# A change to a kernel

A Trainium2 kernel in raw Bass. Each change is traced through the code before it is run; then its result is given, and at the end why.

## The inputs

From the reference program:

~~~python
D_MODEL = 2048
BATCH = 1
SEQ = 256
DEPTH = 1
CHUNK = 64
MIX_WIDTH = D_MODEL
RET_HEADS = 4
RET_DIM = MIX_WIDTH // 2 // RET_HEADS
RET_WIDTH = RET_HEADS * RET_DIM
ATT_Q_HEADS = 16
ATT_KV_HEADS = 2
ATT_GROUP = ATT_Q_HEADS // ATT_KV_HEADS
ATT_DIM = (MIX_WIDTH - RET_WIDTH) // ATT_Q_HEADS
ATT_WIDTH = ATT_Q_HEADS * ATT_DIM
ATT_KV_WIDTH = ATT_KV_HEADS * ATT_DIM
WINDOW = 128
WINDOW_CHUNKS = WINDOW // CHUNK
D_FF = 5632
CONV_WIDTH = 3
RET_ROT_BASE = 10000.0
EPS = 1e-6
IN_WIDTH = 4 * RET_WIDTH + ATT_WIDTH + 2 * ATT_KV_WIDTH
N_MOD = 6
kernel_name = "hybrid_retention_swa_convglu_adaln"
_drawn_inputs = setup_inputs
def setup_inputs(seed: int = 0) -> dict:
    key = jax.random.key(seed)
    ks = jax.random.split(key, 20)
    f32 = jnp.float32
    n = lambda k, shape, s: jax.random.normal(k, shape, f32) * s
    return {
        "x": n(ks[0], (BATCH, SEQ, D_MODEL), 1.0),
        "c": n(ks[1], (BATCH, D_MODEL), 1.0),
        "w_ada": n(ks[2], (DEPTH, D_MODEL, N_MOD * D_MODEL), 0.5 * D_MODEL ** -0.5),
        "b_ada": n(ks[3], (DEPTH, N_MOD * D_MODEL), 0.02),
        "g_mix": 1.0 + n(ks[4], (DEPTH, D_MODEL), 0.05),
        "w_in": n(ks[5], (DEPTH, D_MODEL, IN_WIDTH), D_MODEL ** -0.5),
        "b_in": n(ks[6], (DEPTH, IN_WIDTH), 0.02),
        "sinks": n(ks[7], (DEPTH, ATT_Q_HEADS), 1.0),
        "w_out": n(ks[8], (DEPTH, MIX_WIDTH, D_MODEL), MIX_WIDTH ** -0.5),
        "g_ffn": 1.0 + n(ks[9], (DEPTH, D_MODEL), 0.05),
        "w_up": n(ks[10], (DEPTH, D_MODEL, 2 * D_FF), D_MODEL ** -0.5),
        "w_conv": n(ks[11], (DEPTH, CONV_WIDTH, D_FF), CONV_WIDTH ** -0.5),
        "b_conv": n(ks[12], (DEPTH, D_FF), 0.02),
        "w_down": n(ks[13], (DEPTH, D_FF, D_MODEL), D_FF ** -0.5),
        "w_final_ada": n(ks[14], (D_MODEL, 2 * D_MODEL), 0.5 * D_MODEL ** -0.5),
        "b_final_ada": n(ks[15], (2 * D_MODEL,), 0.02),
        "g_final": 1.0 + n(ks[16], (D_MODEL,), 0.05),
    }
def setup_inputs(seed=0):
    import zlib
    import numpy as np
    out = dict(_drawn_inputs(seed))
    spreads = {}
    factors = {'g_mix': 4.289, 'b_in': 6.597, 'sinks': 8.0, 'g_ffn': 3.695, 'b_conv': 8.0}
    for name, (base, spread) in spreads.items():
        noise = np.random.default_rng([zlib.crc32(name.encode()), seed]).standard_normal(out[name].shape)
        drawn = base * np.exp(spread * noise) if base else spread * noise
        out[name] = __import__('jax').numpy.asarray(drawn.astype(out[name].dtype))
    for name, factor in factors.items():
        out[name] = (out[name] * factor).astype(out[name].dtype)
    return out
~~~

## The kernel

This version passes the check below. Parts that the changes do not touch are left out, as marked.

~~~python
from contextlib import ExitStack
import numpy as np
import concourse.bass as bass
from concourse import mybir
F32 = mybir.dt.float32
F32R = mybir.dt.float32r
ALU = mybir.AluOpType
ACT = mybir.ActivationFunctionType
P = 128
D, S, FF = 2048, 256, 5632
CHUNK = 64
KT = D // P
TT = S // P
RH, RD = 4, 256
AH, AKV, AD = 16, 2, 64
FT = FF // P
EPS = 1e-6
GW = 1024
RING = 4
# ... lines 20 to 23 left out
AK_STEPS = [12, 13, 14, 19]
# ... lines 25 to 27 left out
STEP_DN = STEP_UP + UG * KT
# ... lines 29 to 31 left out
JOB_SH2, JOB_SC2, JOB_GT1, JOB_GT2, JOB_FSC, JOB_FSH = 4, 6, 8, 10, 12, 14
JOBS = 16
def build(nc, x, c, w_ada, b_ada, g_mix, w_in, b_in, sinks, w_out, g_ffn, w_up, w_conv, b_conv,
          w_down, w_final_ada, b_final_ada, g_final, rot, decay, masks, eye, out):
    ctx = ExitStack()
    with ctx:
        def sb(name, shape, dt=F32):
            return ctx.enter_context(nc.sbuf_tensor(name, shape, dt))
        def sem(name):
            return ctx.enter_context(nc.semaphore(name))
        raw = sb("raw", [P, RING, 2 * GW])
        whi = sb("whi", [P, RING, GW], F32R)
        wlo = sb("wlo", [P, RING, GW], F32R)
        hhi = sb("hhi", [P, KT, S], F32R)
        hlo = sb("hlo", [P, KT, S], F32R)
        ada_raw = sb("ada_raw", [P, RING, GW])
        acc = sb("acc", [P, 4, GW])
        xb = sb("xb", [P, TT, D])
        gate = sb("gate", [P, D])
        arena = sb("arena", [P, 12288])
# ... lines 52 to 57 stand in the diff
        rqk_col = sb("rqk_col", [P, 2, 8])
        mod_col = sb("mod_col", [P, 4, KT])
        sink_b = sb("sink_b", [P, AH])
        ssq = sb("ssq", [P, 16])
        rstd = sb("rstd", [P, 8])
        smx = sb("smx", [P, 6, 16])
        aqT = arena[:, 0:2048].rearrange("p (i s) -> p i s", s=S)
        k2 = arena[:, 2048:2560].rearrange("p (i s) -> p i s", s=S)
        av = arena[:, 2560:2816].rearrange("p (t d) -> p t d", d=P)
        cs = arena[:, 2816:3328].rearrange("p (i s) -> p i s", s=S)
        p0 = arena[:, 3328:4352].rearrange("p (h k) -> p h k", k=P)
        p1 = arena[:, 4352:6400].rearrange("p (h k) -> p h k", k=S)
        dec = arena[:, 3328:4864].rearrange("p (h k) -> p h k", k=384)
        sT = arena[:, 4864:6400].rearrange("p (h k) -> p h k", k=384)
        rows = arena[:, 3328:3328 + 4 * 256].rearrange("p (i n) -> p i n", n=256)
        qT = arena[:, 6400:8448].rearrange("p (h e s) -> p h e s", e=2, s=S)
# ... lines 74 to 87 left out
        g_fin = acc[:, 2:4, :].rearrange("p a n -> p (a n)")
        res1_tmp, res2_tmp = (a.rearrange("p i s -> p (i s)") for a in (mod_tmp, glu_tmp[:, 0:2, :]))
        ps = ctx.enter_context(nc.psum_tensor("ps", [P, 8, 512], F32))
        x_in = sem("x_in")
        rows_in = sem("rows_in")
        const_in = sem("const_in")
        late_in = sem("late_in")
        cact_in = sem("cact_in")
        x_again = sem("x_again")
        dec_in = sem("dec_in")
        gfin_in = sem("gfin_in")
        stored = sem("stored")
        raw_in = [sem(f"raw_in{i}") for i in range(RING)]
        ada_in = [sem(f"ada_in{i}") for i in range(2 * RING)]
        bias_in = sem("bias_in")
        hi_ready = sem("hi_ready")
        lo_ready = sem("lo_ready")
        step_done = sem("step_done")
# ... lines 106 to 111 stand in the diff
        ones_ready = sem("ones_ready")
        ssq_ready = sem("ssq_ready")
        xn_ready = sem("xn_ready")
        xt_ps = sem("xt_ps")
        xt_even = sem("xt_even")
        xt_odd = sem("xt_odd")
        cols_ps = sem("cols_ps")
        cols_ready = sem("cols_ready")
        tmp_ready = sem("tmp_ready")
        hhi_ready = sem("hhi_ready")
        hlo_ready = sem("hlo_ready")
        aq_ready = sem("aq_ready")
        k2_ready = sem("k2_ready")
        vt_ps = sem("vt_ps")
        av_ready = sem("av_ready")
        rq_raw = sem("rq_raw")
# ... lines 128 to 160 left out
        glu_silu = sem("glu_silu")
        glu_done = sem("glu_done")
        x2_part = sem("x2_part")
        x2_ssq = sem("x2_ssq")
        fsc_ps = sem("fsc_ps")
        fin_scale = sem("fin_scale")
        x_scaled = sem("x_scaled")
        fsh_ps = sem("fsh_ps")
        y_ready = sem("y_ready")
        dve_link = sem("dve_link")
        block = ctx.enter_context(nc.Block())
        def raw_slot(step):
            return step // 2 % RING
        def raw_of(step):
            return raw[:, raw_slot(step), step % 2 * GW:(step % 2 + 1) * GW]
        def raw_value(step):
# ... lines 177 to 183 stand in the diff
            return ada_raw[:, slot, :] if slot < RING else ada_more[slot - RING]
        def ada_value(job, k):
            return 16 * (2 * job + k // 8 + 1) if job < JOB_SH2 else 16 * (4 * job - 8 + k // RING + 1)
        def x_bank(b):
            return (0, 1, 2, 3, 4, 7, 0, 1)[b]
        def acc_of(job):
# ... lines 190 to 197 stand in the diff
            def load(chunk, src, k=2):
                if chunk >= RING:
                    sp.wait_ge(lo_ready, 2 * (chunk - RING + 1))
                sp.dma_start(raw[:, chunk % RING, :].rearrange("p (k n) -> p k n", k=k), src)\
                    .then_inc(raw_in[chunk % RING], 16)
            xin = x[0].rearrange("(t p) n -> p t n", p=P)
            for t in range(TT):
                sp.dma_start(xb[:, t, :], xin[:, t, :]).then_inc(x_in, 16)
            sp.dma_start(ident[:, :], eye[:, :]).then_inc(rows_in, 16)
            sp.dma_start(rows[0:KT, 0, 0:P], g_mix[0].rearrange("(k p) -> k p", p=P)).then_inc(rows_in, 16)
            sp.dma_start(rows[KT:2 * KT, 0, 0:P], g_ffn[0].rearrange("(k p) -> k p", p=P)).then_inc(rows_in, 16)
            for j in range(2):
                sp.dma_start(rows[FT * j:FT * (j + 1), 1, 0:P],
                             w_conv[0, j].rearrange("(k p) -> k p", p=P)).then_inc(rows_in, 16)
            sp.dma_start(rows[0:FT, 2, 0:P], w_conv[0, 2].rearrange("(k p) -> k p", p=P)).then_inc(rows_in, 16)
            sp.dma_start(rows[FT:2 * FT, 2, 0:P], b_conv[0].rearrange("(k p) -> k p", p=P)).then_inc(rows_in, 16)
# ... lines 214 to 217 left out
            def load_step(step, src, k):
                if step % 2 == 0:
                    sp.wait_ge(lo_ready, step - 2 * RING + 2)
                sp.dma_start(raw_of(step).rearrange("p (k n) -> p k n", k=k), src).then_inc(raw_in[raw_slot(step)], 16)
            for i in range(6):
                sp.wait_ge(ada_in[3], 16 * (i + 1))
# ... lines 224 to 226 left out
            sp.wait_ge(ada_in[7], 16 * 2 * JOB_SH2)
# ... lines 228 to 237 left out
            for col in (COL_RQ, COL_RK, COL_RV, COL_RG):
                if col == COL_RK:
                    sp.dma_start(cs, rot[:, :, :]).then_inc(late_in, 16)
                    sp.dma_start(gate[:, :], b_in[0:1, COL_RV:COL_AQ].broadcast_to([P, D])).then_inc(late_in, 16)
                for i in range(8):
                    k = (2 * i + 8) % KT if col == COL_RG else 2 * i
                    load(chunk, w_in_k[:, k:k + 2, col:col + GW])
# ... lines 245 to 252 left out
            with sp.Fori(0, UG) as g:
                with sp.Fori(0, 2) as half:
                    for i in range(4):
                        sp.wait_ge(lo_ready, g * KT + half * LOOP + (STEP_UP - LOOP + 2 * (i + 1)))
                        slot = raw_slot(STEP_UP + 2 * i)
                        for j in range(2):
                            sp.dma_start(raw[:, slot:slot + 1, j * GW:(j + 1) * GW].rearrange("p a (b n) -> p a b n", b=2),
                                         w_up_k[:, bass.ds(half * LOOP + (2 * i + j), 1), :, bass.ds(g * 512, 512)])\
                                .then_inc(raw_in[slot], 16)
            w_dn_k = w_down[0].rearrange("(k p) n -> p k n", p=P)
            def down_turn(turn, k0, group, slots):
                for n, i in enumerate(slots):
                    sp.wait_ge(lo_ready, turn * LOOP + (STEP_DN - LOOP + 2 * (i + 1)))
                    slot = raw_slot(STEP_DN + 2 * i)
                    sp.dma_start(raw[:, slot, :].rearrange("p (k n) -> p k n", k=2),
                                 w_dn_k[:, bass.ds(k0 + 2 * n, 2), group * GW:(group + 1) * GW])\
                        .then_inc(raw_in[slot], 16)
# ... lines 270 to 276 left out
            sp.dma_start(g_fin, g_final.rearrange("(a n) -> a n", a=1).broadcast_to([P, D])).then_inc(gfin_in, 16)
# ... lines 278 to 286 left out
        def _(pool):
            ada_k = w_ada[0].rearrange("(p k) n -> p k n", k=KT)
            ada_2k = w_ada[0, :, 0:2 * D].rearrange("(p k) (s n) -> p k s n", k=KT, s=2)
            fin_k = w_final_ada.rearrange("(p k) n -> p k n", k=KT)
            def column(job):
                if job < JOB_SH2:
                    return job * 512
                part = {JOB_SH2: 3 * D, JOB_SC2: 4 * D, JOB_GT1: 2 * D, JOB_GT2: 5 * D, JOB_FSC: D, JOB_FSH: 0}
                return part[job - job % 2] + (job % 2) * GW
            def start_acc(job):
                a, col = acc[:, acc_of(job), :], column(job)
                before = [j for j in range(job) if acc_of(j) == acc_of(job)]
                if before and before[-1] < JOB_GT1:
                    pool.wait_ge(ada_red, before[-1] + 1)
                elif before:
                    pool.wait_ge(gt_ps, 2 * (before[-1] - JOB_GT1 + 1))
# ... lines 303 to 310 stand in the diff
                    pool.dma_start(a[0:1, :], b_final_ada[col:col + GW].rearrange("(a n) -> a n", a=1)).then_inc(bias_in, 16)
            def load_unit(job, k, slot):
                col, dst = column(job), ada_of_slot(slot).rearrange("p (a n) -> p a n", a=1)
                if job < JOB_SH2:
                    src = ada_2k[:, bass.ds(k, 1), :, col:col + 512]
                    dst = dst.rearrange("p a (s n) -> p a s n", s=2)
                else:
                    src = (ada_k if job < JOB_FSC else fin_k)[:, bass.ds(k, 1), col:col + GW]
# ... lines 319 to 340 stand in the diff
                if job in (0, JOB_SH2):
                    (four_units if job else eight_units)(job, 0)
                if job in early:
                    next_acc(job)
                if job == 0:
                    eight_units(0, 1)
                elif job < JOB_SH2:
                    with pool.Fori(0, 2) as turn:
                        eight_units(job, turn)
                else:
                    with pool.Fori(1 if job == JOB_SH2 else 0, KT // RING) as turn:
                        four_units(job, turn)
                if job not in early and job < JOBS - 1:
                    next_acc(job)
        @block.scalar
        def _(act):
            def hi(step):
# ... lines 358 to 360 left out
                nc.scalar.activation(whi[:, step % RING, :], raw_of(step), ACT.Copy).then_inc(hi_ready, 1)
            def hi_turn(i, step0, steps):
                if i % 2 == 0:
                    act.wait_ge(raw_in[raw_slot(step0 + i)], steps * (4 if step0 < STEP_DN else 2) + raw_value(step0 + i))
                act.wait_ge(step_done, steps + (step0 + i - RING + 1))
                nc.scalar.activation(whi[:, i % RING, :], raw_of(step0 + i),
                                     ACT.Copy).then_inc(hi_ready, 1)
            def hi_group(step0, start=0, stop=KT):
                for step in range(step0 + start, step0 + stop):
                    hi(step)
            def modulate(k, kind, src, tmp_base, h_base):
                if k >= 2:
                    act.wait_ge(hlo_ready, h_base + k - 1)
                nc.scalar.activation(mod_tmp[:, k % 2, :], src, ACT.Identity, scale=mod_col[:, kind, k:k + 1],
                                     bias=mod_col[:, kind + 1, k:k + 1]).then_inc(tmp_ready, 1)
                act.wait_ge(tmp_ready, tmp_base + k + 1)
                nc.scalar.activation(hhi[:, k, :], mod_tmp[:, k % 2, :], ACT.Copy).then_inc(hhi_ready, 1)
            def root(n, width):
                act.wait_ge(var_ready, n)
                nc.scalar.activation(rstd[:, 0:width], rstd[:, 0:width], ACT.Sqrt).then_inc(rstd_ready, 1)
# ... lines 381 to 386 stand in the diff
                if t:
                    act.wait_ge(ssq_ready, t)
                nc.scalar.activation(sink, xb[:, t, :], ACT.Square, accum_out=ssq[:, t:t + 1]).then_inc(ssq_ready, 1)
            root(1, TT)
            for b in range(0, 8, 2):
                act.wait_ge(xt_ps, b + 1)
                nc.scalar.activation(xT[:, 2 * b:2 * b + 2, :].rearrange("p k s -> p (k s)"), ps[:, x_bank(b), :],
                                     ACT.Copy).then_inc(xt_even, 1)
            act.wait_ge(xt_odd, 4)
            act.wait_ge(xt_even, 4)
            for job in range(4):
                hi_group(4 * job, 0, 4 if job < 3 else 1)
                act.wait_ge(mod_ready, job + 1)
                for k in range(4 * job, 4 * job + 4):
                    modulate(k, 0, xT[:, k, :], 0, 0)
                    if k in (13, 15):
# ... lines 403 to 415 left out
            def key_heads():
                act.wait_ge(step_done, STEP_RQ)
                for head in range(AKV):
                    src = slice(AD * head, AD * (head + 1))
                    for half in range(2):
                        nc.scalar.activation(k2[AD * half:AD * (half + 1), head, :], ps[src, 4, 0:S], ACT.Identity,
                                             bias=conv_col2[src, 2 * FT + 8:2 * FT + 9]).then_inc(k2_ready, 1)
# ... lines 423 to 432 left out
            def att_tile(n):
                act.wait_ge(pt_used, 2 * n + 2)
                nc.scalar.activation(aqT[:, n, :], ps[:, 2 + n % 2, 0:S], ACT.Copy).then_inc(att_ready, 1)
            def probs_out(batch, h):
# ... lines 437 to 440 left out
                nc.scalar.activation(pT[:, h % 2, :], ps[:, h % 2, 0:320], ACT.Copy).then_inc(pt_done, 1)
# ... lines 442 to 449 left out
            def mix_hi(b):
                act.wait_ge(mixt_ps, b + 1)
                nc.scalar.activation(hhi[:, 2 * b:2 * b + 2, :].rearrange("p k s -> p (k s)"), ps[:, 4 + b, :],
                                     ACT.Copy).then_inc(hhi_ready, 1)
            for p in range(STEP_WO0 - STEP_RQ):
# ... lines 455 to 457 left out
                elif p == 2:
                    key_heads()
                elif p in (12, 13):
                    exps(0, p - 12)
                elif p == 18:
                    retention_in(STEP_RK, qT, 0, rq_raw)
                elif p == 34:
# ... lines 465 to 476 left out
                if 59 <= p < 63:
                    i = p - 59
                    act.wait_ge(att_ready, 2 * i + 2)
                    nc.scalar.activation(hhi[:, 8 + 2 * i:10 + 2 * i, :], aqT[:, 2 * i:2 * i + 2, :], ACT.Copy)\
                        .then_inc(hhi_ready, 1)
            for i in range(KT):
# ... lines 483 to 485 left out
                elif i == 4:
# ... lines 487 to 490 left out
                elif i in (8, 9):
# ... lines 492 to 495 left out
            def gate_out(n, blocks, bank0):
                for i, b in enumerate(blocks):
                    act.wait_ge(gt_ps, n + i + 1)
                    nc.scalar.activation(gate[:, b * 512:(b + 1) * 512], ps[:, bank0 + i, :], ACT.Copy).then_inc(gt_ready, 1)
# ... lines 500 to 507 left out
            for i in range(KT):
# ... lines 509 to 511 left out
                elif i in (6, 8, 10, 12):
                    squares((i - 6) // 2, x1_part, x1_ssq, sink)
                elif i == 15:
# ... lines 515 to 520 left out
            for b in range(4):
                cb = slice(b * 512, (b + 1) * 512)
                nc.scalar.activation(xn[:, 1, cb], xb[:, 1, cb], ACT.Copy, scale=rstd[:, 1:2]).then_inc(xn2_act, 1)
# ... lines 524 to 528 left out
            def glu_linear(slot, tile, src):
                nc.scalar.activation(slot, src, ACT.Identity, scale=conv_col2[:, bass.ds(tile, 1)],
                                     bias=conv_col2[:, bass.ds(tile + FT, 1)]).then_inc(glu_lin, 1)
            def glu_act(slot, tile):
                act.wait_ge(glu_conv, tile * 2 + 2)
                nc.scalar.activation(slot, slot, ACT.Silu).then_inc(glu_silu, 1)
# ... lines 535 to 545 left out
            def down_turn(turn, tile0, tile_of=None):
                for i in range(LOOP):
                    hi_turn(i, STEP_DN, turn * LOOP)
                    tile = tile0 + i if tile_of is None else tile_of(i)
                    nc.scalar.activation(hhi[:, i, :], actT[:, bass.ds(tile * S, S)], ACT.Copy).then_inc(hhi_ready, 1)
# ... lines 551 to 573 left out
        @block.vector
        def _(dve):
            links = [0]
            def link(ins):
                links[0] += 1
                ins.then_inc(dve_link, 1)
                dve.wait_ge(dve_link, links[0])
            def lo(step):
                dve.wait_ge(hi_ready, step + 1)
                nc.vector.tensor_tensor(wlo[:, step % RING, :], raw_of(step), whi[:, step % RING, :],
                                        ALU.subtract).then_inc(lo_ready, 1)
            def lo_turn(i, step0, steps):
                dve.wait_ge(hi_ready, steps + (step0 + i + 1))
                nc.vector.tensor_tensor(wlo[:, i % RING, :], raw_of(step0 + i),
                                        whi[:, i % RING, :], ALU.subtract).then_inc(lo_ready, 1)
            def ada_row(a, w, c_col):
# ... lines 590 to 617 stand in the diff
                    else:
                        ins = nc.vector.scalar_tensor_tensor(dst, src, 1.0, g_col[:, kind // 2, k:k + count],
                                                             ALU.add, ALU.mult)
                    if kind == parts[-1][0]:
                        ins.then_inc(mod_ready, 1)
                    else:
                        link(ins)
            def h_lo(k, base):
                dve.wait_ge(hhi_ready, base + k + 1)
                return nc.vector.tensor_tensor(hlo[:, k, :], mod_tmp[:, k % 2, :], hhi[:, k, :],
                                               ALU.subtract).then_inc(hlo_ready, 1)
# ... lines 629 to 663 stand in the diff
                h_lo(4 * job, 0)
                for i in range(4):
                    if i < 3:
                        h_lo(4 * job + i + 1, 0)
                    if job < 3:
# ... lines 669 to 680 stand in the diff
                lo(AQ_STEPS[12] + i)
                if i:
                    unit(i - 1)
            def values_out():
                dve.wait_ge(const_in, 16 * 2)
                dve.wait_ge(vt_ps, 1)
                nc.vector.tensor_copy(av.rearrange("p t d -> p (t d)"), ps[:, 3, 0:2 * P]).then_inc(av_ready, 1)
            def rotate(dst, raw_done, n, i):
                ev, od = dst[:, :, 0, :], dst[:, :, 1, :]
                cos, sin = (cs[:, j:j + 1, :].broadcast_to([P, RH, S]) for j in range(2))
                if i == 0:
                    dve.wait_ge(raw_done, 2 * RH)
                    dve.wait_ge(late_in, 16 * 2)
                    if n:
                        dve.wait_ge(rot_done, n)
                    ins = nc.vector.tensor_tensor(rot_tmp[:, 0], od, sin, ALU.mult)
                elif i == 1:
                    ins = nc.vector.tensor_tensor(rot_tmp[:, 1], ev, sin, ALU.mult)
                elif i == 2:
                    dve.wait_ge(rot_done, n + 2)
                    ins = nc.vector.tensor_tensor(ev, ev, cos, ALU.mult)
                elif i == 3:
                    ins = nc.vector.tensor_tensor(od, od, cos, ALU.mult)
                elif i == 4:
                    dve.wait_ge(rot_done, n + 3)
                    ins = nc.vector.tensor_tensor(ev, ev, rot_tmp[:, 0], ALU.subtract)
                else:
                    dve.wait_ge(rot_done, n + 4)
                    ins = nc.vector.tensor_tensor(od, od, rot_tmp[:, 1], ALU.add)
                ins.then_inc(rot_done, 1)
            def scores_out(batch, i):
# ... lines 712 to 714 left out
                nc.vector.tensor_tensor_reduce(pt[:, i // 2, :], ps[:, i % 4, 0:(1 + t) * P], mk, 1.0, -3e38,
                                               ALU.add, ALU.max, smx[:, 0, i:i + 1]).then_inc(sc_done, 1)
# ... lines 717 to 724 left out
            def normalise(batch, part):
                if part == 0:
                    dve.wait_ge(exp_done, 16 * batch + 16)
                    dve.wait_ge(esink, batch + 1)
                    link(nc.vector.tensor_tensor(smx[:, 5, :], smx[:, 3, :], smx[:, 4, :], ALU.add))
# ... lines 730 to 742 left out
            for p in range(STEP_WO0 - STEP_RQ):
# ... lines 744 to 751 left out
                elif 14 <= p < 18:
                    normalise(0, p - 14)
                elif 20 <= p < 26:
                    rotate(qT, rq_raw, 0, p - 20)
                elif 28 <= p < 34:
# ... lines 757 to 760 left out
                elif 37 <= p < 41:
                    normalise(1, p - 37)
                elif 41 <= p < 47:
                    rotate(kT, rk_raw, 6, p - 41)
                elif p == 48:
# ... lines 766 to 768 left out
                elif p in (50, 51):
# ... lines 770 to 772 left out
                    for b in range(2):
                        nc.vector.tensor_tensor(v_sb[:, t, b * 512:(b + 1) * 512], ps[:, 4 + 2 * t + b, :],
                                                gate[:, b * 512:(b + 1) * 512], ALU.add).then_inc(v_ready, 1)
                elif p in (55, 57, 59, 61):
# ... lines 777 to 785 left out
            for i in range(KT):
                lo(STEP_WO0 + i)
                if i == 2:
                    dve.wait_ge(step_done, STEP_WO0)
                    for n in range(4):
                        t, b = n // 2, n % 2
                        nc.vector.tensor_tensor(g_sb[:, t, b * 512:(b + 1) * 512], ps[:, n, :],
                                                gate[:, GW + b * 512:GW + (b + 1) * 512], ALU.add).then_inc(g_raw, 1)
                elif i == 3:
                    dve.wait_ge(o_ssq, 8)
                    rstd_of(rstd[:, 0:8], ssq[:, 0:8], RD)
                elif i in (5, 6):
# ... lines 798 to 804 left out
                elif i in (9, 10):
# ... lines 806 to 813 left out
            def residual(n, bank0, part, gt_base, res_tmp):
# ... lines 815 to 818 left out
                nc.vector.tensor_tensor(xs, xs, res_tmp, ALU.add).then_inc(part, 1)
# ... lines 820 to 833 left out
            def total_rstd(done):
# ... lines 835 to 837 left out
                link(nc.vector.tensor_tensor(half, s[:, :, 0, :], s[:, :, 1, :], ALU.add))
                link(nc.vector.tensor_tensor(rstd[:, 0:2].rearrange("p (t b) -> p t b", b=1), half[:, :, 0:1], half[:, :, 1:2],
                                             ALU.add))
                rstd_of(rstd[:, 0:2], rstd[:, 0:2], D)
# ... lines 842 to 845 left out
            for b in range(4):
                cb = slice(b * 512, (b + 1) * 512)
# ... lines 848 to 854 left out
            def taps(tile, bank_tiles, slot, bank):
                dve.wait_ge(glu_lin, bank_tiles)
                for d in (1, 2):
                    if d == 2:
                        dve.wait_ge(glu_conv, tile * 2 + 1)
                    nc.vector.scalar_tensor_tensor(slot(d), bank(d), conv_col[:, bass.ds(tile + (2 - d) * FT, 1)], slot(d),
                                                   ALU.mult, ALU.add).then_inc(glu_conv, 1)
            def glu_product(tile, slot, b_branch):
                dve.wait_ge(glu_silu, tile + 1)
                return nc.vector.tensor_tensor(actT[:, bass.ds(tile * S, S)], slot, b_branch, ALU.mult)
# ... lines 865 to 883 left out
            def down_turn(turn, ada_of=None):
                for i in range(LOOP):
# ... lines 886 to 890 left out
                    if ada_of is not None and i % 2:
                        ada_of(i // 2)
            def down_tile(turn, i):
                if type(turn) is int:
# ... lines 895 to 916 left out
            for b in range(4):
                dve.wait_ge(fsc_ps, b + 1)
                g = g_fin[:, b * 512:(b + 1) * 512]
                nc.vector.scalar_tensor_tensor(g, ps[:, b, :], 1.0, g, ALU.add, ALU.mult).then_inc(fin_scale, 1)
# ... lines 921 to 933 left out
            for t in range(TT):
                for q in range(2):
# ... lines 936 to 938 left out
                    if q == 0:
                        nc.vector.scalar_tensor_tensor(blocks, blocks, rstd[:, t:t + 1], ps[:, 0:2, :],
                                                       ALU.mult, ALU.add).then_inc(y_ready, 1)
                    else:
                        link(nc.vector.scalar_tensor_tensor(xs, xs, rstd[:, t:t + 1], g_fin[:, GW:D], ALU.mult, ALU.mult))
                        nc.vector.tensor_tensor(blocks, blocks, ps[:, 2:4, :], ALU.add).then_inc(y_ready, 1)
        @block.tensor
        def _(pe):
            def passes(out_ap, lhs, rhs, start, skip):
                nc.tensor.matmul(out_ap, lhs[0], rhs[0], start=start, stop=False, skip_group_check=skip)
                nc.tensor.matmul(out_ap, lhs[0], rhs[1], start=False, stop=False, skip_group_check=skip)
                return nc.tensor.matmul(out_ap, lhs[1], rhs[0], start=False, stop=True, skip_group_check=skip)
            def columns(slot, k, start, bank_of, cols=None, order=range(4), free=None):
                for b in order:
                    if free and free[b]:
                        pe.wait_ge(*free[b])
                    for m in (2 * b, 2 * b + 1):
                        c0 = cols(m) if cols else slice(m * P, (m + 1) * P)
                        last = passes(bank_of(b)[:, (m % 2) * S:(m % 2 + 1) * S],
                                      (whi[:, slot, c0], wlo[:, slot, c0]), (hhi[:, k, :], hlo[:, k, :]),
                                      start and m % 2 == 0, True)
                last.then_inc(step_done, 1)
            def tokens(slot, k, start, bank0, order=range(4), free=None, final=False):
                for n in order:
                    if free and free[n]:
                        pe.wait_ge(*free[n])
                    t, b = n // 2, n % 2
                    ts, cb = slice(t * P, (t + 1) * P), slice(b * 512, (b + 1) * 512)
                    last = passes(ps[:, bank0 + n, :], (hhi[:, k, ts], hlo[:, k, ts]),
                                  (whi[:, slot, cb], wlo[:, slot, cb]), start, True)
                    if final and n < 3:
                        last.then_inc(out_ps, 1)
# ... lines 971 to 977 stand in the diff
            def sum_rows(job, bank0, done):
                pe.wait_ge(ada_acc, rows_before(job + 1))
# ... lines 980 to 996 stand in the diff
                if k == 12:
                    pe.wait_ge(xt_even, 1)
                if k == 14:
                    pe.wait_ge(xt_odd, 1)
                for t in range(TT):
                    c0 = (k % 2) * S + t * P
                    last = nc.tensor.transpose(ps[:, x_bank(k // 2), c0:c0 + P], xn1[:, t, k * P:(k + 1) * P], ident[:, :])
                if k % 2:
                    last.then_inc(xt_ps, 1)
            pe.wait_ge(xt_even, 4)
            pe.wait_ge(xt_odd, 4)
            for col, n, src in ((0, 2 * KT, rows[0:2 * KT, 0, 0:P]), (32, 2 * FT, rows[0:2 * FT, 1, 0:P]),
                                (128, 2 * FT + 10, rows[0:2 * FT + 10, 2, 0:P]), (256, 8, rows[0:8, 3, 0:RD:2]),
                                (264, 8, rows[0:8, 3, 1:RD:2])):
                nc.tensor.transpose(ps[:, 4, col:col + n], src, ident[0:n, 0:n]).then_inc(cols_ps, 1)
            def keys_values(n):
                pe.wait_ge(lo_ready, AK_STEPS[n] + 1)
                slot = AK_STEPS[n] % RING
                for i in range(AK_TILES):
                    k, c0 = AK_TILES * n + i, i * AKV_W
                    for part in range(2):
                        c = slice(c0 + part * P, c0 + (part + 1) * P)
# ... lines 1019 to 1033 stand in the diff
                        keys_values(i)
                for i in range(4):
                    k = 4 * job + i
# ... lines 1037 to 1044 stand in the diff
            def att_scores(batch, i):
                n, h, t = 16 * batch + i, i // 2, i % 2
                if i >= 4:
                    pe.wait_ge(sc_done, n - 3)
                half = slice(AD * (h % 2), AD * (h % 2 + 1))
                nc.tensor.matmul(ps[:, i % 4, 0:(1 + t) * P], aqT[half, 4 * batch + h // 2, t * P:(t + 1) * P],
                                 k2[half, batch, 0:(1 + t) * P], start=True, stop=True).then_inc(sc_ps, 1)
            def att_values(batch, h):
                n = 8 * batch + h
                pe.wait_ge(pt_done, n + 1)
                if h % 2 == 0 and h >= 4:
                    pe.wait_ge(att_ready, n // 2 - 1)
                o = ps[AD * (h % 2):AD * (h % 2 + 1), 2 + (h // 2) % 2, :]
                v0, v1 = (av[:, t, AD * batch:AD * (batch + 1)] for t in range(TT))
                pr = pT[:, h % 2, :]
                nc.tensor.matmul(o[:, 0:P], v0, pr[:, 0:P], start=True, stop=True, skip_group_check=True)
                nc.tensor.matmul(o[:, P:2 * P], v1, pr[:, 192:320], start=False, stop=False, skip_group_check=True)
                last = nc.tensor.matmul(o[:, P:P + 64], v0, pr[:, P:192], start=False, stop=True, skip_group_check=True)
                last.then_inc(pt_used, 1)
            def att_head(batch, h):
                n = 8 * batch + h
                if h < 8:
# ... lines 1067 to 1069 left out
                    bank = ps[:, h % 2, :]
                    nc.tensor.transpose(bank[:, 0:P], p0[:, h, :], ident[:, :])
                    nc.tensor.transpose(bank[:, P:192], p1[0:64, h, 0:P], ident[0:64, 0:64])
                    nc.tensor.transpose(bank[:, 192:320], p1[:, h, P:2 * P], ident[:, :]).then_inc(pt_ps, 1)
                if h:
                    att_values(batch, h - 1)
            def ret_scores(h):
                for m, cols in ((0, slice(0, S)), (1, slice(P, S))):
                    o = ps[:, 4 + h, m * S:m * S + cols.stop - cols.start]
                    for e in range(2):
                        last = nc.tensor.matmul(o, kT[:, h, e, m * P:(m + 1) * P], qT[:, h, e, cols],
                                                start=m == 0 and e == 0, stop=e == 1, skip_group_check=True)
                last.then_inc(st_ps, 1)
            def ret_values(h):
# ... lines 1084 to 1086 left out
                nc.tensor.matmul(o[:, 0:RD], sT[:, h, 0:P], v0, start=True, stop=True, skip_group_check=True)
                nc.tensor.matmul(o[:, RD:2 * RD], sT[:, h, P:2 * P], v0, start=False, stop=False, skip_group_check=True)
                nc.tensor.matmul(o[:, RD:2 * RD], sT[:, h, S:S + P], v1, start=False, stop=True, skip_group_check=True)\
# ... lines 1090 to 1095 left out
            for p in range(STEP_WO0 - STEP_RQ):
# ... lines 1097 to 1101 left out
                elif step < STEP_RG:
# ... lines 1103 to 1105 left out
                if 1 <= p < 9:
                    if p == 1:
                        pe.wait_ge(aq_ready, 8)
                        for t in range(TT):
                            last = nc.tensor.transpose(ps[:, 3, t * P:(t + 1) * P], avT[:, t * P:(t + 1) * P], ident[:, :])
                        last.then_inc(vt_ps, 1)
# ... lines 1112 to 1115 left out
                elif 15 <= p < 24:
                    att_head(0, p - 15)
                elif 25 <= p < 31:
# ... lines 1119 to 1122 left out
                elif 37 <= p < 46:
                    att_head(1, p - 37)
                elif p == 46:
# ... lines 1126 to 1128 left out
                elif p in (52, 54, 56, 58):
# ... lines 1130 to 1133 left out
                elif p in (57, 59, 61, 63):
                    ret_values((p - 57) // 2)
            for i in range(KT):
# ... lines 1137 to 1140 left out
                if i in (5, 6):
                    for b in (2 * (i - 5), 2 * (i - 5) + 1):
                        pe.wait_ge(mix_ready, 2 * b + 2)
                        for j in range(4):
                            k, t = 2 * b + j // 2, j % 2
                            last = nc.tensor.transpose(ps[:, 4 + b, j * P:(j + 1) * P], g_sb[:, t, k * P:(k + 1) * P],
                                                       ident[:, :])
                        last.then_inc(mixt_ps, 1)
# ... lines 1149 to 1158 left out
            def x_tiles(k0):
# ... lines 1160 to 1164 left out
                for k in (k0, k0 + 1):
                    for t in range(TT):
                        c0 = (k % 2) * S + t * P
                        last = nc.tensor.transpose(ps[:, (k // 2) % 4, c0:c0 + P], xn[:, t, k * P:(k + 1) * P], ident[:, :])
                    last.then_inc(xn2_ps, 1)
# ... lines 1170 to 1210 left out
_INS = ["x", "c", "w_ada", "b_ada", "g_mix", "w_in", "b_in", "sinks", "w_out", "g_ffn", "w_up", "w_conv", "b_conv",
# ... lines 1212 to 1219 left out
    seen = (pos[None, :] // CHUNK) >= (pos[:, None] // CHUNK)
# ... lines 1221 to 1229 left out
def kernel(**inputs):
# ... lines 1231 to 1235 left out
    for name, a in given.items():
        arrays[f"in_{name}"] = a
        args.append(nc.dram_tensor(f"in_{name}", a.shape, mybir.dt.from_np(a.dtype), kind="ExternalInput").ap())
    args.append(nc.dram_tensor("out_y", (1, S, D), F32, kind="ExternalOutput").ap())
# ... lines 1240 to 1242 left out
~~~

## The check

Each version is built for the chip and then run in the instruction-level simulator with its race detector on. The run must end, and the outputs must be finite and agree with the reference within bounds. A version can fail by a data race, a semaphore race, a deadlock, NaN or inf, wrong values, a read of memory that it has not written, or a refusal by the build. The simulator fills memory that was never written with NaN and refuses most reads of bytes that still belong to an earlier tile.

## Change 1, to the kernel above

~~~diff
--- before.py
+++ after.py
@@ -52,6 +52,8 @@
         ident = sb("ident", [P, P])
         ones = sb("ones", [P, P])
         c_act = sb("c_act", [P, KT])
+        c_pad = sb("c_pad", [P, KT, 32])
+        pick = sb("pick", [P, 2])
         g_col = sb("g_col", [P, 2, KT])
         conv_col = sb("conv_col", [P, 2 * FT])
         conv_col2 = sb("conv_col2", [P, 2 * FT + 10])
@@ -106,6 +108,7 @@
         acc_zero = sem("acc_zero")
         ada_acc = sem("ada_acc")
         ada_pe = sem("ada_pe")
+        pad_zero = sem("pad_zero")
         ada_red = sem("ada_red")
         mod_ready = sem("mod_ready")
         cact_ready = sem("cact_ready")
@@ -177,7 +180,10 @@
             chunks = range(raw_slot(step), step // 2 + 1, RING)
             return sum(32 if STEP_UP <= 2 * chunk < STEP_DN or chunk in MIXED_CHUNKS else 16 for chunk in chunks)
         def rows_before(job):
-            return 13 * job if type(job) is int and job < JOB_SH2 else KT * job - 3 * JOB_SH2
+            return job if type(job) is int and job < JOB_SH2 else KT * job - 15 * JOB_SH2
+        def bias_value(job):
+            return 32 * (job + 1) if type(job) is int and job < JOB_SH2 else 16 * job + 16 * (JOB_SH2 + 1)
+        PAIRS = KT // 2
         def ada_slot(job, k):
             return k % (2 * RING) if job < JOB_SH2 else k % RING
         def ada_of_slot(slot):
@@ -190,8 +196,8 @@
             return job % 4 if job < JOB_GT2 else (job - JOB_GT2) % 4
         def mod_parts(job):
             if job < JOB_SH2:
-                return [(1, 4 * job, 4, 0), (0, 4 * job, 4, 4)]
-            return [(3 if job < JOB_SC2 else 2, 8 * (job % 2), 8, 0)]
+                return [(1, 4 * job, 4, slice(0, 8, 2)), (0, 4 * job, 4, slice(1, 8, 2))]
+            return [(3 if job < JOB_SC2 else 2, 8 * (job % 2), 8, slice(0, 8))]
         H_ATT, H_RET, H_UP, H_ACT = KT, KT + 4, KT + 8, 2 * KT + 8
         @block.sync
         def _(sp):
@@ -303,8 +309,9 @@
                 nc.gpsimd.memset(a, 0.0).then_inc(acc_zero, 1)
                 pool.wait_ge(acc_zero, job + 1)
                 if job < JOB_SH2:
-                    src = b_ada[0:1, 0:2 * D].rearrange("a (s n) -> a s n", s=2)[:, :, col:col + 512]
-                    pool.dma_start(a[0:1, :].rearrange("a (s n) -> a s n", s=2), src).then_inc(bias_in, 16)
+                    for j in range(2):
+                        pool.dma_start(a[32 * j:32 * j + 1, 0:512], b_ada[0:1, j * D + col:j * D + col + 512])\
+                            .then_inc(bias_in, 16)
                 elif job < JOB_FSC:
                     pool.dma_start(a[0:1, :], b_ada[0:1, col:col + GW]).then_inc(bias_in, 16)
                 else:
@@ -319,22 +326,26 @@
                 pool.dma_start(dst, src).then_inc(ada_in[slot], 16)
             def eight_units(job, turn):
                 for i in range(2 * RING):
-                    if i % RING == 0 and (job or turn):
-                        pool.wait_ge(ada_pe, turn * 2 + (RING * job + i // RING - 1))
-                    elif job or turn:
-                        pool.wait_ge(ada_acc, turn * 7 + (rows_before(job) - 6 + i - 1 - i // RING))
+                    if i % 2 == 0 and (job or turn):
+                        pool.wait_ge(ada_pe, turn * RING + (PAIRS * job - RING + i // 2 + 1))
                     load_unit(job, turn * 8 + i, i)
             def four_units(job, turn):
                 for i in range(RING):
                     if job == JOB_SH2 and type(turn) is int:
-                        pool.wait_ge(*((ada_acc, rows_before(3) + 6 + i) if i else (ada_pe, 4 * RING - 1)))
+                        pool.wait_ge(ada_pe, PAIRS * JOB_SH2 - RING + i // 2 + 1)
                     else:
                         pool.wait_ge(ada_acc, turn * RING + (rows_before(job) - RING + i + 1))
                     load_unit(job, turn * RING + i, i)
+            nc.gpsimd.memset(c_pad[:, :, :], 0.0).then_inc(pad_zero, 1)
             start_acc(0)
             nc.gpsimd.memset(ones[:, :], 1.0).then_inc(ones_ready, 1)
+            nc.gpsimd.memset(pick[:, :], 0.0).then_inc(ones_ready, 1)
+            pool.wait_ge(ones_ready, 2)
+            for j in range(4):
+                nc.gpsimd.memset(pick[32 * j:32 * (j + 1), j % 2:j % 2 + 1], 1.0).then_inc(ones_ready, 1)
+            pool.wait_ge(ones_ready, 6)
             def next_acc(job):
-                pool.wait_ge(bias_in, 16 * (job + 1))
+                pool.wait_ge(bias_in, bias_value(job))
                 start_acc(job + 1)
             early = (0, 1, 2, 4, 5, 6, 8)
             for job in range(JOBS):
@@ -381,6 +392,9 @@
             act.dma_start(c_act[:, :], c[0].rearrange("(p k) -> p k", k=KT)).then_inc(cact_in, 16)
             act.wait_ge(cact_in, 16)
             nc.scalar.activation(c_act[:, :], c_act[:, :], ACT.Silu).then_inc(cact_ready, 1)
+            act.wait_ge(pad_zero, 1)
+            act.wait_ge(cact_ready, 1)
+            nc.scalar.activation(c_pad[:, :, 0], c_act[:, :], ACT.Copy).then_inc(cact_ready, 1)
             act.wait_ge(x_in, 32)
             sink = arena[:, 6400:8448]
             for t in range(TT):
@@ -590,28 +604,26 @@
                 nc.vector.scalar_tensor_tensor(a, w, c_col, a, ALU.mult, ALU.add).then_inc(ada_acc, 1)
             def ada(job, k):
                 if k == 0:
-                    dve.wait_ge(bias_in, 16 * (job + 1))
+                    dve.wait_ge(bias_in, bias_value(job))
                 dve.wait_ge(ada_in[ada_slot(job, k)], ada_value(job, k))
-                before = rows_before(job) + (k - 1 - k // RING if job < JOB_SH2 else k)
-                if before:
-                    dve.wait_ge(ada_acc, before)
+                dve.wait_ge(ada_acc, rows_before(job) + k)
                 ada_row(acc[:, acc_of(job), :], ada_of_slot(ada_slot(job, k)), c_act[:, k:k + 1])
-            def pe_row(job):
-                dve.wait_ge(ada_pe, RING * (job + 1))
-                dve.wait_ge(ada_acc, rows_before(job) + 12)
-                a = acc[0:1, acc_of(job), :].rearrange("p (b n) -> p b n", b=2)
-                nc.vector.tensor_tensor(a, a, ps[0:1, 5:7, :], ALU.add).then_inc(ada_acc, 1)
+            def pe_rows(job):
+                dve.wait_ge(bias_in, bias_value(job))
+                dve.wait_ge(ada_pe, PAIRS * (job + 1))
+                a = acc[:, acc_of(job), 0:512]
+                nc.vector.tensor_tensor(a, ps[:, 5 + job % 2, :], a, ALU.add).then_inc(ada_acc, 1)
             def ada_turn(job, buf, turn, i):
                 if i == 0:
-                    dve.wait_ge(bias_in, job * 16 + 16)
+                    dve.wait_ge(bias_in, job * 16 + 16 * (JOB_SH2 + 1))
                 dve.wait_ge(ada_in[i], job * 64 + turn * 16 + ada_value(JOB_SH2, 0) - 64 * JOB_SH2)
                 dve.wait_ge(ada_acc, rows_before(job) + turn * RING + i)
                 ada_row(acc[:, bass.ds(buf, 1), :], ada_raw[:, i:i + 1, :], c_act[:, bass.ds(turn * RING + i, 1)])
             def mod_cols(job, bank, col0):
                 dve.wait_ge(ada_red, job + 1)
                 parts = mod_parts(job)
-                for kind, k, count, col in parts:
-                    src = ps[:, bank, col0 + col:col0 + col + count]
+                for kind, k, count, cols in parts:
+                    src = ps[:, bank, col0:col0 + 8][:, cols]
                     dst = mod_col[:, kind, k:k + count]
                     if kind % 2:
                         ins = nc.vector.tensor_copy(dst, src)
@@ -629,35 +641,24 @@
             def rstd_of(dst, src, n):
                 link(nc.vector.tensor_scalar(dst, src, 1.0 / n, EPS, ALU.mult, ALU.add))
                 nc.vector.reciprocal(dst, dst).then_inc(var_ready, 1)
-            dve.wait_ge(cact_ready, 1)
-            for k in (1, 2, 3):
-                ada(0, k)
             dve.wait_ge(ssq_ready, 2)
             rstd_of(rstd[:, 0:2], ssq[:, 0:2], D)
-            ada(0, 5)
             dve.wait_ge(rstd_ready, 1)
             for t in range(TT):
                 nc.vector.tensor_scalar(xn1[:, t, :], xb[:, t, :], rstd[:, t:t + 1], None, ALU.mult).then_inc(xn_ready, 1)
-            for b, k in ((1, 6), (3, 7), (5, 9), (7, 10)):
-                ada(0, k)
+            dve.wait_ge(cact_ready, 2)
+            for b in (1, 3, 5, 7):
                 dve.wait_ge(xt_ps, b + 1)
                 nc.vector.tensor_copy(xT[:, 2 * b:2 * b + 2, :].rearrange("p k s -> p (k s)"), ps[:, x_bank(b), :])\
                     .then_inc(xt_odd, 1)
-            ada(0, 11)
-            ada(0, 13)
             dve.wait_ge(cols_ps, 5)
             for dst, col, count in ((g_col[:, :, :].rearrange("p i k -> p (i k)"), 0, 2 * KT), (conv_col[:, :], 32, 2 * FT),
                                     (conv_col2[:, :], 128, 2 * FT + 10),
                                     (rqk_col[:, :, :].rearrange("p e h -> p (e h)"), 256, 16)):
                 nc.vector.tensor_copy(dst, ps[:, 4, col:col + count]).then_inc(cols_ready, 1)
-            ada(0, 14)
-            ada(0, 15)
-            pe_row(0)
+            pe_rows(0)
             dve.wait_ge(cols_ready, 4)
             for job in range(4):
-                nxt = [k for k in range(KT) if k % RING] if job < 3 else []
-                for k in nxt[:1]:
-                    ada(job + 1, k)
                 if job == 3:
                     lo(AK_STEPS[0])
                 mod_cols(job, 7, 8 * job)
@@ -669,12 +670,8 @@
                         lo(AQ_STEPS[4 * job + i])
                     elif i in (0, 2):
                         lo(AK_STEPS[1 + i // 2])
-                    for k in nxt[1 + 2 * i:3 + 2 * i]:
-                        ada(job + 1, k)
-                for k in nxt[9:]:
-                    ada(job + 1, k)
                 if job < 3:
-                    pe_row(job + 1)
+                    pe_rows(job + 1)
             def unit(n):
                 ada(4 + n // KT, n % KT)
             for i in range(5):
@@ -971,7 +968,10 @@
                 last.then_inc(step_done, 1)
             def sum_columns(job, bank, col0):
                 pe.wait_ge(ada_acc, rows_before(job + 1))
-                for i in range(8):
+                for i in range(4 if job < JOB_SH2 else 0):
+                    last = nc.tensor.matmul(ps[:, bank, col0 + 2 * i:col0 + 2 * i + 2],
+                                            acc[:, acc_of(job), i * P:(i + 1) * P], pick[:, :], start=True, stop=True)
+                for i in range(0 if job < JOB_SH2 else 8):
                     last = nc.tensor.matmul(ps[:, bank, col0 + i:col0 + i + 1], acc[:, acc_of(job), i * P:(i + 1) * P],
                                             ones[:, 0:1], start=True, stop=True)
                 last.then_inc(ada_red, 1)
@@ -980,17 +980,20 @@
                 for b in range(2):
                     nc.tensor.matmul(ps[:, bank0 + b, :], ones[:, :], acc[:, acc_of(job), b * 512:(b + 1) * 512],
                                      start=True, stop=True).then_inc(done, 1)
-            def ada_unit(job, turn):
-                k = turn * RING
-                slot = ada_slot(job, k)
-                pe.wait_ge(ada_in[slot], ada_value(job, k))
-                for b in range(2):
-                    last = nc.tensor.matmul(ps[0:1, 5 + b, :], c_act[:, k:k + 1], ada_of_slot(slot)[:, b * 512:(b + 1) * 512],
-                                            start=turn == 0, stop=True, skip_group_check=True)
+            def ada_pair(job, n):
+                for j in range(2):
+                    k = 2 * n + j
+                    slot = ada_slot(job, k)
+                    pe.wait_ge(ada_in[slot], ada_value(job, k))
+                    for b in range(2):
+                        row = 32 * (2 * j + b)
+                        last = nc.tensor.matmul(ps[row:row + 32, 5 + job % 2, :], c_pad[:, k, :],
+                                                ada_of_slot(slot)[:, b * 512:(b + 1) * 512],
+                                                start=n == 0, stop=True, skip_group_check=True)
                 last.then_inc(ada_pe, 1)
-            pe.wait_ge(cact_ready, 1)
-            ada_unit(0, 0)
-            ada_unit(0, 1)
+            pe.wait_ge(cact_ready, 2)
+            for n in range(4):
+                ada_pair(0, n)
             pe.wait_ge(rows_in, 16 * 9)
             pe.wait_ge(xn_ready, TT)
             for k in range(KT):
@@ -1019,15 +1022,13 @@
                         last = passes(ps[:, 4, part * S:(part + 1) * S], (whi[:, slot, c], wlo[:, slot, c]),
                                       (hhi[:, k, :], hlo[:, k, :]), k == 0 and part == 0, True)
                 last.then_inc(step_done, 1)
-            ada_unit(0, 2)
-            ada_unit(0, 3)
-            pe.wait_ge(ones_ready, 1)
+            for n in range(4, 8):
+                ada_pair(0, n)
+            pe.wait_ge(ones_ready, 6)
             for job in range(4):
                 if job:
                     pe.wait_ge(mod_ready, job)
                 sum_columns(job, 7, 8 * job)
-                if job < 3:
-                    ada_unit(job + 1, 0)
                 if job == 3:
                     pe.wait_ge(cols_ready, 4)
                     for i in range(3):
@@ -1037,8 +1038,9 @@
                     pe.wait_ge(hlo_ready, k + 1)
                     pe.wait_ge(lo_ready, AQ_STEPS[k] + 1)
                     columns(AQ_STEPS[k] % RING, k, k == 0, lambda b: ps[:, b, :])
-                    if job < 3 and i < 3:
-                        ada_unit(job + 1, i + 1)
+                    if job < 3:
+                        ada_pair(job + 1, 2 * i)
+                        ada_pair(job + 1, 2 * i + 1)
             keys_values(3)
             def split_dims(m):
                 return slice((m // 2) * RD + m % 2, (m // 2 + 1) * RD, 2)
~~~

### Trace

1. Diff in order.
- SBUF: `c_pad` [P,16,32] and `pick` [P,2] are new. Semaphore `pad_zero` is new.
- `rows_before` gives one row per job below 4; `bias_value` and `PAIRS` = 8 are new.
- `mod_parts` now carries column slices.
- Pool: two bias DMAs per early job, to partitions 0 and 32 of `acc`; slot waits on `ada_pe`; memsets of `c_pad` and `pick`; `ones_ready` reaches 6.
- ACT: copy of `c_act` into `c_pad[:, :, 0]`, raising `cact_ready` to 2.
- DVE: early `ada` calls are removed; `pe_rows` reads `ps[:, 5 + job % 2, :]`; `mod_cols` slices with a stride.
- PE: `sum_columns` uses `pick` for jobs 0 to 3; `ada_pair` writes four 32-partition strips of bank 5 or 6, with new placements.

2. SBUF space, in bytes per partition. raw 32768; whi, wlo, hhi, hlo, ada_raw, acc and xb 7 x 16384 = 114688; gate 8192; arena 49152: 204800. Small tensors: 512 + 512 + 64 + 128 + 352 + 392 + 64 + 256 + 64 + 64 + 32 + 384 = 2824. New: 2048 + 8. Total 209680 against about 208 KiB (224 KiB less the 16 KiB scratch, which the Trainium skill's SBUF page gives). It fits by about 3100 bytes, with little alignment loss possible. Lines 74 to 87 are left out; the printed neighbours there are arena or acc views.

3. `c_pad` initialisation. Pool: `nc.gpsimd.memset(c_pad[:, :, :], 0.0).then_inc(pad_zero, 1)`. ACT: `act.wait_ge(pad_zero, 1)`, `act.wait_ge(cact_ready, 1)`, then the copy. PE: `pe.wait_ge(cact_ready, 2)`. Both writes precede every PE read, and the same-engine read of `c_act` after Silu has its wait.

4. `pick`. Pool zeros it, waits `ones_ready` 2, then writes strips 0, 32, 64, 96 in columns 0, 1, 0, 1, giving 6. The strips are disjoint, so their mutual order is irrelevant. `pe.wait_ge(ones_ready, 6)` precedes the first `sum_columns`. All increments are needed for 6, so no subset can meet it.

5. Operands of `ada_pair`. Stationary `c_pad[:, k, :]` is [128,32]; moving is [128,512] F32; output `ps[row:row+32, ...]` is [32,512], one bank. Rows are 0, 32, 64, 96. Is 96 allowed? The tensor page lists output starts at 0/32/64/96 as column tiles. All four use the same row tile (K = 128), so same-bank writes are in different column tiles only, which the PSUM page allows.

6. Do the `start` flags wipe another strip? `start=n == 0` occurs once per strip: k=0 for rows 0 and 32, k=1 for rows 64 and 96. The PSUM page gives the zero region as bank x written quadrants, and each matmul writes exactly one quadrant. Seven later pairs accumulate onto each. Stationary columns 1 to 31 are zero, so all 128 partitions are written before `pe_rows` reads them.

7. Arithmetic. Row 32*(2j+b): b=0 in strips 0 and 2, b=1 in strips 1 and 3. `pick` column 0 adds strips 0 and 2, column 1 adds 1 and 3. Bias for s=0 sits at partition 0 and for s=1 at partition 32, once each. `sum_columns` puts column block i at `col0 + 2*i` and `+1`. `slice(0, 8, 2)` takes b=0 for kind 1 (shift) and `slice(1, 8, 2)` takes b=1 for kind 0, the same meaning as the old columns 0 to 3 and 4 to 7. Four elements match `count` 4. Jobs from 4 on take `slice(0, 8)`.

8. Slot reuse. For job 0, turn 1, i=0: `turn * RING + (PAIRS * job - RING + i // 2 + 1)` = 1, pair 0 done, slots 0 and 1 free. Job 1, turn 0, i=6: 8-4+3+1 = 8, pair 7 (k=14,15, slots 6,7) done. Job 3, turn 1, i=6: 4+24-4+4 = 28, the fourth pair of job 3 (k=6,7). Matmuls complete in program order, so the increment on the fourth matmul covers both slots.
Job 4, first turn: i=0 waits 29, i=2 waits 30: job 3 pairs 4 and 5, k=8 to 11, slots 0 to 3. Correct. Turn 1 waits `ada_acc` 4+4-4+i+1 = 5+i, the row of k=i.

9. `ada_acc` totals. `pe_rows` raises it to 1..4; `rows_before(4)` = 64-60 = 4; `rows_before(5)` = 20, sixteen rows later. `sum_columns(3)` waits 4. A register job takes the same linear formula. Consistent.

10. `bias_in`. Jobs 0 to 3 give 32, 64, 96, 128; job 4 gives 16*4+80 = 144; job 5 gives 160. `next_acc` waits `bias_value(job)` before the next DMA, so later increments cannot fill an earlier wait. Both early DMAs are needed for 32. The memset of `acc` precedes them through `acc_zero`, so the bias wait in `pe_rows` also orders the memset.

11. PSUM banks. `x_bank` never yields 5 or 6; `columns` uses 0 to 3 and `keys_values` bank 4. Job 2 rewrites bank 5 in PE's job 1 loop, after `sum_columns(1)` waited `ada_acc` 2, so `pe_rows(0)` has ended. Job 3 rewrites bank 6 in loop 2, after `ada_acc` 3. `pe_rows(job + 1)` waits all eight pairs, and PE's next instruction on that bank comes after `sum_columns(job + 1)`. No collision. Bank 7 keeps `pe.wait_ge(mod_ready, job)`.

12. Deadlock? PE runs pairs (0,0..3), transposes, pairs (0,4..7), then sum. Pool's turn 1 needs `ada_pe` 1 to 4 and `bias_in` 32. DVE reaches `pe_rows(0)` after the transpose copies, none needing later PE work. In loop 0, PE's columns need `lo` for k=0..3, issued by DVE before `pe_rows(1)`, which waits 16. PE then gives those pairs without another DVE row.
SP pacing: `ada_in[3]` at 16, 32, 48, 64, 80, 96 requires `ada_pe` 0, 2, 6, 10, 14, 18. Pair 10 follows columns k=0, pair 14 columns k=2, pair 18 columns k=4. Lines 224 to 226 are left out; six chunks of two steps would put steps 10 and 11 behind the last wait, needed before columns k=8. `ada_in[7]` at 128 needs `ada_pe` 28, after columns k=9. No cycle on that reading.

13. Removed waits. DVE no longer consumes `ada_more` in jobs 0 to 3; PE does. Its view and next writer are in left-out lines. Every later DVE or ACT item passes `ada_red` 4 or `mod_ready` 4, after PE's last read. The old PE already read slot 4. Nothing printed overwrites it earlier.

14. `pe_rows` has one PSUM and one SBUF input, legal. Its `acc` result goes only to PE through `ada_acc`; start_acc(4) waits `ada_red` 1 before reusing acc 0.

15. The printed lines show no fault. The riskiest access is the bank 5/6 rewrite by the next job but one, closed by `pe.wait_ge(ada_acc, rows_before(job + 1))`; second is `c_pad` space, closed by the byte sum. The residual doubt is the hidden aliasing of `ada_more` and SP's pacing. The forecast is a pass.

Verdict before the run: it passes the check (chance of passing: 84 in 100).

### Result

The version passed the check. It also gave the right result on a Trainium2 chip.

## Why change 1 passed

A near version failed with a data race:

~~~text
RaceCondition: Serialization hazard (Pool instruction with Q7 core 0 writing SBUF partitions 32-47 then Pool instruction with Q7 core 2 writing SBUF partitions 32-47): the earlier instruction is Pool instruction #12 and engine Pool is only synchronized with Pool instructions through #10 when the current instruction issues; two Q7 cores both reading, or both writing, the same 16 SBUF partitions at the same time can corrupt data and hang the Pool engine (seen on trn2 hardware). Make the Pool engine wait for the earlier instruction's completion before it issues the current one.
Earlier instruction:
[cut]
~~~

From that version to this one:

~~~diff
--- before.py
+++ after.py
@@ -344,4 +344,5 @@
             for j in range(4):
                 nc.gpsimd.memset(pick[32 * j:32 * (j + 1), j % 2:j % 2 + 1], 1.0).then_inc(ones_ready, 1)
+            pool.wait_ge(ones_ready, 6)
             def next_acc(job):
                 pool.wait_ge(bias_in, bias_value(job))
~~~

The place most easily broken is on the Pool queue. The strips `pick[32 * j:32 * (j + 1), ...]` start at partitions 0, 32, 64 and 96. Q7 cores are counted from the operand's start partition, as the message shows by naming core 0 on partitions 32-47. The strip at 32 is therefore written with core 0 on partitions 32-47, whereas a memset over all 128 partitions gives those to core 2.

Before the strips, `pool.wait_ge(ones_ready, 2)` finishes the full memset of `pick`. After them, `pool.wait_ge(ones_ready, 6)` finishes all four strips before any later Pool compute instruction. The next one is the full-height memset in `start_acc(1)`, reached through `next_acc(0)`. Its `bias_in` wait covers the bias DMAs, not the strips.

The near version lacks only that wait of 6, and its message names exactly this: core 0 writing 32-47, then core 2 writing 32-47, with Pool synchronized only through #10 while the earlier instruction is #12. The two memsets write different tensors, so no shared bytes are needed. The deciding rule is in the message. The GPSIMD page supports one part of it: consecutive Pool instructions are no barrier between cores. The PE's own `pe.wait_ge(ones_ready, 6)` does not hold Pool back.

The trace in hindsight. The pass was forecast without closing the risk that the near run exposes. Step 4 checked the strips' bytes and PE's wait of 6, but never Pool's own wait of 6 or which Q7 core serves partitions 32-47.



The sums recount: 209680 bytes against about 208 KiB, `ada_pe` 28 and 29, `bias_in` 144.

The `start` and bank checks of steps 6 and 11 rest on printed lines and hold. Steps 12 and 13 leaned on left-out lines for SP's pacing and the `ada_more` view. The simulator pass settles both for the checker, and the correct chip run shows no harm from them there.

To carry over. When Pool memsets with a nonzero start partition are added, check that Pool waits for their completion before its next memset whose start gives the same 16 partitions to another Q7 core, even if that memset writes a different tensor.
